# A change to a kernel

A Trainium2 kernel in Tile. Each change is traced through the code before it is run; then its result is given, and at the end why.

## The inputs

From the reference program:

~~~python
D_MODEL = 2048
BATCH = 1
SEQ = 256
DEPTH = 1
POOL_WINDOWS = (2, 4, 8, 16)
N_POOL_GROUPS = len(POOL_WINDOWS)
POOL_WIDTH = D_MODEL // 2
POOL_GROUP = POOL_WIDTH // N_POOL_GROUPS
HEAD_DIM = 128
ATTN_WIDTH = D_MODEL // 2
ATTN_HEADS = ATTN_WIDTH // HEAD_DIM
MOBA_BLOCK = 256
MOBA_TOPK = 3
Q_CHUNK = 64
IN_PROJ_WIDTH = POOL_WIDTH + 3 * ATTN_WIDTH + 2 * D_MODEL
N_GROUPS = 4
EXPERTS_PER_GROUP = 4
N_EXPERTS = N_GROUPS * EXPERTS_PER_GROUP
EXPERT_TOPK = 2
D_EXPERT = D_MODEL // 2
RMS_EPS = 1e-6
NEG_INF = -1e30
kernel_name = "hybrid_pool_moba_hmoe_block"
_drawn_inputs = setup_inputs
def setup_inputs(seed: int = 0) -> dict:
    key = jax.random.key(seed)
    ks = jax.random.split(key, 18)
    f32 = jnp.float32
    L = DEPTH
    def nrm(k, shape, scale):
        return jax.random.normal(k, shape, f32) * scale
    return {
        "x": nrm(ks[0], (BATCH, SEQ, D_MODEL), 1.0),
        "norm_mix": 1.0 + nrm(ks[1], (L, D_MODEL), 0.02),
        "w_in": nrm(ks[2], (L, D_MODEL, IN_PROJ_WIDTH), D_MODEL ** -0.5),
        "w_pool": nrm(ks[3], (L, N_POOL_GROUPS, POOL_GROUP, POOL_GROUP), POOL_GROUP ** -0.5),
        "pool_scale": 1.0 + nrm(ks[4], (L, POOL_WIDTH), 0.02),
        "w_branch_pool": nrm(ks[5], (L, POOL_WIDTH, D_MODEL), POOL_WIDTH ** -0.5),
        "w_branch_attn": nrm(ks[6], (L, ATTN_WIDTH, D_MODEL), ATTN_WIDTH ** -0.5),
        "w_out": nrm(ks[7], (L, D_MODEL, D_MODEL), D_MODEL ** -0.5),
        "norm_ffn": 1.0 + nrm(ks[8], (L, D_MODEL), 0.02),
        "w_r_group": nrm(ks[9], (L, D_MODEL, N_GROUPS), D_MODEL ** -0.5),
        "b_r_group": nrm(ks[10], (L, N_GROUPS), 0.01),
        "w_r_expert": nrm(ks[11], (L, N_GROUPS, D_MODEL, EXPERTS_PER_GROUP), D_MODEL ** -0.5),
        "b_r_expert": nrm(ks[12], (L, N_GROUPS, EXPERTS_PER_GROUP), 0.01),
        "w_gate": nrm(ks[13], (L, N_EXPERTS, D_MODEL, D_EXPERT), D_MODEL ** -0.5),
        "w_up": nrm(ks[14], (L, N_EXPERTS, D_MODEL, D_EXPERT), D_MODEL ** -0.5),
        "w_down": nrm(ks[15], (L, N_EXPERTS, D_EXPERT, D_MODEL), D_EXPERT ** -0.5),
        "norm_final": 1.0 + nrm(ks[16], (D_MODEL,), 0.02),
    }
def setup_inputs(seed=0):
    import zlib
    import numpy as np
    out = dict(_drawn_inputs(seed))
    spreads = {}
    factors = {'norm_mix': 4.903,
     'pool_scale': 2.81,
     'norm_ffn': 7.661,
     'b_r_group': 27.344,
     'b_r_expert': 22.725,
     'norm_final': 24.525}
    for name, (base, spread) in spreads.items():
        noise = np.random.default_rng([zlib.crc32(name.encode()), seed]).standard_normal(out[name].shape)
        drawn = base * np.exp(spread * noise) if base else spread * noise
        out[name] = __import__('jax').numpy.asarray(drawn.astype(out[name].dtype))
    for name, factor in factors.items():
        out[name] = (out[name] * factor).astype(out[name].dtype)
    return out
~~~

## The kernel

This version passes the check below.

~~~python
import math
from contextlib import ExitStack
import numpy as np
import concourse.bass as bass
import concourse.tile as tile
from concourse import mybir
from concourse._compat import with_exitstack
from concourse.bass import ds
F32 = mybir.dt.float32
F32R = mybir.dt.float32r
I32 = mybir.dt.int32
U32 = mybir.dt.uint32
BF16 = mybir.dt.bfloat16
AF = mybir.ActivationFunctionType
ALU = mybir.AluOpType
AX = mybir.AxisListType
PSUM = bass.MemoryType.PSUM
P = 128
D = 2048
S = 256
NT = S // P
KD = D // P
PW = 1024
HD = 128
NH = 8
NE = 16
NG = 4
DE = 1024
WINDOWS = (2, 4, 8, 16)
EPS = 1e-6
CAP = 64
NP = NE // 2
BIG = 1e30
KC = 4
CH = KC * 512
NRAW, NXW, NLW = 2, 5, 2
RW = 32
NBUSY = 40
NWARM = 18
@with_exitstack
def block_kernel(ctx, tc, A):
    nc = tc.nc
    out = A["out"]
    pe, act, dve, pool, sp = nc.tensor, nc.scalar, nc.vector, nc.gpsimd, nc.sync
    const = ctx.enter_context(tc.tile_pool(name="const", bufs=1))
    acc = const.tile([P, NT, D], F32, name="acc")
    ident = const.tile([P, P], F32, name="ident")
    tri = const.tile([P, 2, P], BF16, name="tri")
    iota = const.tile([P, CAP + 1], F32, name="iota")
    sel4 = const.tile([P, RW], F32, name="sel4")
    gmix = const.tile([P, KD], F32, name="gmix")
    gffn = const.tile([P, KD], F32, name="gffn")
    pscale = const.tile([P, 8], F32, name="pscale")
    br = const.tile([P, RW], F32, name="br")
    st = const.tile([P, 64], F32, name="st")
    halfc = const.tile([P, 2], F32, name="halfc")
    posm = const.tile([P, NT, NE], F32, name="posm")
    W = const.tile([P, NT, NE], F32, name="W")
    ovf = const.tile([P, 1], I32, name="ovf")
    gfin = const.tile([KD, P], F32, name="gfin")
    wraw = ctx.enter_context(tc.tile_pool(name="wraw", bufs=NRAW))
    ps = ctx.enter_context(tc.tile_pool(name="ps", bufs=2, space=PSUM))
    def pmm(shape=(P, 512), **k):
        return ps.tile(list(shape), F32, name="mm", bufs=4, **k)
    def ptp(shape=(P, 512)):
        return ps.tile(list(shape), F32, name="tp", bufs=2)
    def psc(shape=(P, 512)):
        return ps.tile(list(shape), F32, name="sc", bufs=2)
    act.dma_start(out=gmix, in_=A["norm_mix"])
    pool.memset(halfc, -0.5)
    def sum_eps(ssq, v):
        dve.tensor_reduce(v, ssq, AX.X, ALU.add)
        dve.tensor_scalar(v, v, 1.0 / D, EPS, ALU.mult, ALU.add)
    def rms(part, v0, rstd, k):
        v, y, z = (st[:, c + k:c + k + 1] for c in (40, 42, 44))
        pool.tensor_scalar(v, part, 1.0 / D, v0, ALU.mult, ALU.add)
        pool.tensor_tensor(y, v, halfc[:, 0:1], ALU.pow)
        pool.tensor_tensor(z, y, y, ALU.mult)
        pool.tensor_tensor(z, z, v, ALU.mult)
        pool.tensor_scalar(z, z, -0.5, 1.5, ALU.mult, ALU.add)
        pool.tensor_tensor(rstd, y, z, ALU.mult)
    d16 = [ctx.enter_context(tc.tile_pool(name=f"d16{i}", bufs=1, side="right")) for i in range(2)]
    dense = ctx.enter_context(ExitStack())
    dw, dn = (dense.enter_context(tc.tile_pool(name=n, bufs=2, side="right")) for n in ("dw", "dn"))
    astack = ExitStack()
    atp = astack.enter_context(tc.tile_pool(name="atp", bufs=2, side="right"))
    xstack = ExitStack()
    xp = xstack.enter_context(tc.tile_pool(name="xp", bufs=1))
    xp.tile([P, 24], F32, name="shift")
    xh = xp.tile([P, KD, S], F32R, name="xh")
    xl = xp.tile([P, KD, S], F32R, name="xl")
    dist = atp.tile([P, 384], F32, name="dist", bufs=1)
    warm = atp.tile([P, 256], BF16, name="warm", bufs=1)
    dve.memset(warm, 1.0)
    wps = psc((P, 256))
    for _ in range(NWARM):
        pe.matmul(wps, warm[:, 0:P], warm, start=True, stop=True)
    wr = dn.tile([P, KD, RW], F32, name="wr", bufs=1)
    def home(i, name, dtype, shape):
        return d16[i].tile(list(shape), dtype, name=name, tag="home", bufs=1)
    acts = [home(i, f"act{i}", F32, (P, 2, D)) for i in range(2)]
    def act8(i, a, b):
        return acts[i // 2][:, i % 2, 0:a * b].rearrange("p (a b) -> p a b", b=b)
    def t2(name, shape=(P, 512), dtype=F32):
        return dn.tile(list(shape), dtype, name=name, tag="t2", bufs=4)
    def split_raw(src, raw, parts, also=None):
        n = CH // parts
        for i in range(parts):
            c = slice(i * n, (i + 1) * n)
            sp.dma_start(out=raw[:, c], in_=src[:, c])
        res = []
        for h in range(2):
            wh = dw.tile([P, CH // 2], F32R, name="wh", bufs=2)
            wl = dw.tile([P, CH // 2], F32R, name="wl", bufs=2)
            m = min(n, CH // 2)
            for i in range(CH // 2 // m):
                c = slice(i * m, (i + 1) * m)
                o = slice(h * CH // 2 + i * m, h * CH // 2 + (i + 1) * m)
                act.copy(wh[:, c], raw[:, o])
                if also is not None:
                    also(2 * h + i)
                dve.tensor_tensor(wl[:, c], raw[:, o], wh[:, c].bitcast(F32), ALU.subtract)
            res.append((wh.rearrange("p (k n) -> p k n", n=512), wl.rearrange("p (k n) -> p k n", n=512)))
        return res
    def project(src, nchunk, stat, before=None, loaded=None, parts=1, after=None, also=None):
        res = [pmm() for _ in range(NT)]
        K = nchunk * KC
        for c in range(nchunk):
            if before is not None:
                before(c)
            if c % 2 == 0:
                raw = wraw.tile([P, 2 * CH], F32, name="raw")
            halves = split_raw(src[c], raw[:, c % 2 * CH:(c % 2 + 1) * CH], parts, also if c == 0 else None)
            if loaded is not None:
                loaded(c)
            def high(ki, t):
                k = c * KC + ki
                w = halves[ki // 2][0][:, ki % 2]
                pe.matmul(res[t], stat(0, k, t), w, start=(k == 0), stop=False)
                pe.matmul(res[t], stat(1, k, t), w, start=False, stop=False)
            def low(ki, t):
                k = c * KC + ki
                pe.matmul(res[t], stat(0, k, t), halves[ki // 2][1][:, ki % 2], start=False, stop=(k == K - 1))
            if after is not None and c == nchunk - 1:
                for t in range(NT):
                    for h in range(2):
                        for f in (high, low):
                            for ki in range(2):
                                f(2 * h + ki, t)
                    after(res, t)
            else:
                for h in range(2):
                    for f in (high, low):
                        for ki in range(2):
                            for t in range(NT):
                                f(2 * h + ki, t)
        return res
    rstd = st[:, 2:4]
    xt = [act8(1 + i, 8, S) for i in range(2)]
    def turned(k):
        return xt[k // 8][:, k % 8]
    def load_xt(c, eng, cuts):
        i = 0
        for j in cuts:
            eng.dma_start(out=xt[c // 2][:, 4 * c % 8 + i:4 * c % 8 + j], in_=A["x_t"][c, :, i:j])
            i = j
    def split_x(c, ks=range(4)):
        for k in (4 * c + i for i in ks):
            act.activation(xh[:, k], turned(k), AF.Copy, scale=gmix[:, k:k + 1])
            dve.scalar_tensor_tensor(xl[:, k], turned(k), gmix[:, k:k + 1], xh[:, k].bitcast(F32),
                                     op0=ALU.mult, op1=ALU.subtract)
    def x_first(c):
        if c == 0:
            load_xt(0, act, (1, 2, 4))
    def x_next(c):
        if c + 1 < 4:
            load_xt(c + 1, sp, (4,))
            split_x(c + 1)
    def rows(c):
        if c < NT:
            sp.dma_start(out=acc[:, c], in_=A["x"][c])
    def row_norm():
        for t in range(NT):
            for c in range(4):
                junk = t2("junk")
                act.activation(junk, acc[:, t, c * 512:(c + 1) * 512], AF.Square,
                               accum_out=st[:, 8 + 4 * t + c:9 + 4 * t + c])
            sum_eps(st[:, 8 + 4 * t:11 + 4 * t], st[:, 48 + t:49 + t])
            rms(st[:, 11 + 4 * t:12 + 4 * t], st[:, 48 + t:49 + t], rstd[:, t:t + 1], t)
    def xstat(part, k, t):
        return (xl if part else xh)[:, k, t * P:(t + 1) * P]
    win = A["w_in"]
    def in_block(nb, **kw):
        return project([win[nb, c] for c in range(4)], 4, xstat, **kw)
    band = act8(3, 4, 384)
    u = act8(0, NT, PW)
    r0 = in_block(0, before=x_first, loaded=x_next, parts=4, also=lambda i: split_x(0, (i,)))
    r1 = in_block(1, loaded=rows)
    row_norm()
    for b, r in enumerate((r0, r1)):
        for t in range(NT):
            act.activation(u[:, t, b * 512:(b + 1) * 512], r[t], AF.Copy, scale=rstd[:, t:t + 1])
    wpool = act8(1, 8, 256)
    def tables(c):
        if c == 0:
            sp.dma_start(out=ident, in_=A["c_ident"])
            sp.dma_start(out=pscale, in_=A["pool_scale"])
            sp.dma_start(out=wpool, in_=A["w_pool"].rearrange("p g k n -> p (g k) n"))
            sp.dma_start(out=band, in_=A["c_band"])
        if c == 2:
            sp.dma_start(out=dist, in_=A["c_dist"])
            sp.dma_start(out=iota, in_=A["c_iota"])
            trif = t2("trif", (P, 2, P))
            sp.dma_start(out=trif, in_=A["c_tri"])
            pool.tensor_copy(tri, trif)
            sp.dma_start(out=sel4, in_=A["c_sel"])
            sp.dma_start(out=gffn, in_=A["norm_ffn"])
            sp.dma_start(out=gfin, in_=A["norm_final"])
            sp.dma_start(out=wr, in_=A["w_r"])
            sp.dma_start(out=br, in_=A["b_r"].partition_broadcast(P))
    yph = xp.tile([P, 8, S], F32R, name="yph")
    ypl = xp.tile([P, 8, S], F32R, name="ypl")
    def pooled(g):
        mx = t2("mx", (P, 2, S))
        for j in range(2):
            c = 2 * g + j
            pm = psc((P, S))
            pe.matmul(pm, u[:, 0, c * P:(c + 1) * P], band[:, g, 0:256], start=True, stop=False)
            pe.matmul(pm[:, P:S], u[:, 1, c * P:(c + 1) * P], band[:, g, 256:384], start=False, stop=True)
            act.copy(mx[:, j], pm)
        for j in range(2):
            c = 2 * g + j
            pm = psc((P, S))
            for kk in range(2):
                pe.matmul(pm, wpool[:, 2 * g + kk, j * P:(j + 1) * P], mx[:, kk], start=(kk == 0), stop=(kk == 1))
            act.activation(yph[:, c], pm, AF.Copy, scale=pscale[:, c:c + 1])
            dve.scalar_tensor_tensor(ypl[:, c], pm, pscale[:, c:c + 1], yph[:, c].bitcast(F32),
                                     op0=ALU.mult, op1=ALU.subtract)
    kT = act8(2, NH, S)
    v = act8(3, NT, PW)
    for dst, b0 in ((kT, 4), (None, 2)):
        for b in range(2):
            r = in_block(b0 + b, loaded=tables if b0 + b == 4 else None)
            if b0 + b == 4:
                for g in range(4):
                    pooled(g)
            if b0 == 2 and b == 0:
                dst = qT = act8(1, NH, S)
            elif b0 == 2:
                dst = qT
            for t in range(NT):
                tmp = t2("qk")
                act.activation(tmp, r[t], AF.Copy, scale=rstd[:, t:t + 1])
                tp = ptp((P, 4, P))
                for h in range(4):
                    pe.transpose(tp[:, h], tmp[:, h * P:(h + 1) * P], ident)
                dve.tensor_copy(dst[:, 4 * b:4 * b + 4, t * P:(t + 1) * P], tp)
    for b in range(2):
        r = in_block(6 + b)
        for t in range(NT):
            act.activation(v[:, t, b * 512:(b + 1) * 512], r[t], AF.Copy, scale=rstd[:, t:t + 1])
    oh = xp.tile([P, NH, S], F32R, name="oh")
    ol = xp.tile([P, NH, S], F32R, name="ol")
    scale = HD ** -0.5
    for h in range(NH):
        slope = 2.0 ** (-8.0 * (h + 1) / NH)
        sc = psc((P, 384))
        pe.matmul(sc[:, 0:P], qT[:, h, 0:P], kT[:, h, 0:P], start=True, stop=True)
        pe.matmul(sc[:, P:384], qT[:, h, P:S], kT[:, h, :], start=True, stop=True)
        a = atp.tile([P, 384], F32, name="att", bufs=3)
        dve.scalar_tensor_tensor(a, dist, -slope / scale, sc, op0=ALU.mult, op1=ALU.add)
        sm = atp.tile([P, 8], F32, name="sm", bufs=4)
        dve.tensor_reduce(sm[:, 0:1], a[:, 0:P], AX.X, ALU.max)
        dve.tensor_reduce(sm[:, 1:2], a[:, P:384], AX.X, ALU.max)
        dve.tensor_scalar(sm[:, 2:4], sm[:, 0:2], -scale, None, ALU.mult)
        act.activation(a[:, 0:P], a[:, 0:P], AF.Exp, bias=sm[:, 2:3], scale=scale, accum_out=sm[:, 4:5])
        act.activation(a[:, P:384], a[:, P:384], AF.Exp, bias=sm[:, 3:4], scale=scale, accum_out=sm[:, 5:6])
        dve.reciprocal(sm[:, 6:8], sm[:, 4:6])
        dve.tensor_scalar(a[:, 0:P], a[:, 0:P], sm[:, 6:7], None, ALU.mult)
        dve.tensor_scalar(a[:, P:384], a[:, P:384], sm[:, 7:8], None, ALU.mult)
        tp = ptp((P, 384))
        pe.transpose(tp[:, 0:P], a[:, 0:P], ident)
        pe.transpose(tp[:, P:S], a[:, P:S], ident)
        pe.transpose(tp[:, S:384], a[:, S:384], ident)
        pt = atp.tile([P, 384], F32, name="pt", bufs=2)
        act.copy(pt, tp)
        po = psc((P, S))
        pe.matmul(po, v[:, 0, h * HD:(h + 1) * HD], pt[:, 0:S], start=True, stop=False)
        pe.matmul(po[:, P:S], v[:, 1, h * HD:(h + 1) * HD], pt[:, S:384], start=False, stop=True)
        act.copy(oh[:, h], po)
        dve.tensor_tensor(ol[:, h], po, oh[:, h].bitcast(F32), ALU.subtract)
    astack.close()
    pool.tensor_tensor(wr, wr, gffn.unsqueeze(2).to_broadcast([P, KD, RW]), ALU.mult)
    mT2 = [home(i, f"mT{i}", F32R, (P, 2, 2, KC, S)) for i in range(2)]
    mT = [mT2[j // 2][:, j % 2] for j in range(4)]
    for j in range(4):
        gates = []
        for b0 in (8, 12):
            r = in_block(b0 + j)
            gs = []
            for t in range(NT):
                g_ = t2("gate")
                act.activation(g_, r[t], AF.Sigmoid, scale=rstd[:, t:t + 1])
                gs.append(g_)
            gates.append(gs)
        for bi, (wb, (hi, lo)) in enumerate(((A["w_bp"], (yph, ypl)), (A["w_ba"], (oh, ol)))):
            r = project([wb[j, c] for c in range(2)], 2,
                        lambda part, k, t: (lo if part else hi)[:, k, t * P:(t + 1) * P])
            for t in range(NT):
                dve.tensor_tensor(gates[bi][t], gates[bi][t], r[t], ALU.mult)
        for t in range(NT):
            dve.tensor_tensor(gates[0][t], gates[0][t], gates[1][t], ALU.add)
        for c in range(2):
            tp = ptp((P, 2, S))
            for i in range(2):
                for t in range(NT):
                    pe.transpose(tp[:, i, t * P:(t + 1) * P],
                                 gates[0][t][:, (2 * c + i) * P:(2 * c + i + 1) * P], ident)
            hi, lo = (mT[j][:, p_, 2 * c:2 * c + 2] for p_ in range(2))
            act.copy(hi, tp)
            dve.tensor_tensor(lo, tp, hi.bitcast(F32), ALU.subtract)
    xstack.close()
    moe = ctx.enter_context(ExitStack())
    w2p = moe.enter_context(tc.tile_pool(name="w2p", bufs=NXW, reuse_waits="tile"))
    W3 = ["w30", "w31"]
    ring = ["w2"] * NXW + ["w30"] + ["raw"] * NRAW + ["w31"]
    pools = {"w2": w2p, "raw": wraw}
    names = iter(["w2"] * NXW + ["w4", "w30", "raw", "raw", "w31", "w5"] + ring * 40)
    def slot(names):
        nm = next(names)
        if nm in W3:
            return home(W3.index(nm), nm, F32, (P, 2, CH))
        return pools[nm].tile([P, 2, CH], F32, name=nm)
    def order(get):
        for fh in range(2):
            for m in ("w_gate", "w_up"):
                for c in range(4):
                    yield get(m, fh, c)
        for nb in range(4):
            for c in range(2):
                yield get("w_down", nb, c)
    class Stream:
        def __init__(self, srcs, names, halved=0):
            self.srcs, self.names, self.halved, self.ready, self.n = list(srcs), names, halved, [], 0
        def load(self, count, eng=sp):
            for _ in range(count):
                t_, src = slot(self.names), self.srcs[self.n]
                self.n += 1
                n = 1 if self.n <= len(self.srcs) - self.halved else 2
                for h in range(n):
                    c = slice(h * CH // n, (h + 1) * CH // n)
                    eng.dma_start(out=t_[:, :, c], in_=src[..., c])
                self.ready.append(t_.rearrange("p e (k n) -> p e k n", k=KC))
        def take(self):
            if not self.ready:
                self.load(1)
            return self.ready.pop(0)
    main = Stream((s_ for p_ in range(NP) for s_ in order(lambda m, i, c: A[m][p_, i, c])), names, halved=1)
    r2 = st[:, 4:6]
    rt = moe.enter_context(tc.tile_pool(name="rt", bufs=1))
    L = rt.tile([P, NT, RW], F32, name="L")
    gm = rt.tile([P, NT, 8], F32, name="gm")
    gi = rt.tile([P, NT, 8], U32, name="gi")
    em = rt.tile([P, NT, NE], F32, name="em")
    e8 = rt.tile([P, NT, 8], F32, name="e8")
    ei = rt.tile([P, NT, 8], U32, name="ei")
    fi = rt.tile([P, NT, 4], F32, name="fi")
    sel = rt.tile([P, NT, 4], F32, name="sel")
    ex = rt.tile([P, NT, 4], F32, name="ex")
    sm = rt.tile([P, 8, NT], F32, name="rsm")
    M = rt.tile([P, NT, NE], BF16, name="M")
    lgs = dn.tile([P, NT, P], F32, name="lgs", bufs=1)
    def residual(res, t, nb):
        a = acc[:, t, nb * 512:(nb + 1) * 512]
        dve.tensor_tensor(a, a, res[t], ALU.add)
        junk = t2("junk")
        act.activation(junk, a, AF.Square, accum_out=st[:, 8 + 4 * t + nb:9 + 4 * t + nb])
        if nb == 2:
            sum_eps(st[:, 8 + 4 * t:11 + 4 * t], st[:, 48 + t:49 + t])
        if nb == 3:
            rms(st[:, 11 + 4 * t:12 + 4 * t], st[:, 48 + t:49 + t], r2[:, t:t + 1], t)
    def turn(t, nb):
        a = acc[:, t, nb * 512:(nb + 1) * 512]
        tp = ptp((P, 4, P))
        x2 = t2("x2", (P, 4, P))
        for i in range(4):
            pe.transpose(tp[:, i], a[:, i * P:(i + 1) * P], ident)
        act.copy(x2[:, 0:2], tp[:, 0:2])
        (dve.tensor_copy if nb == 3 else act.copy)(x2[:, 2:4], tp[:, 2:4])
        lg = psc((P, P))
        for i in range(4):
            pe.matmul(lg[i * RW:(i + 1) * RW], wr[:, 4 * nb + i], x2[:, i], start=True, stop=True)
        if nb == 0:
            dve.tensor_copy(lgs[:, t], lg)
        else:
            dve.tensor_tensor(lgs[:, t], lgs[:, t], lg, ALU.add)
    def logits(t):
        lgp = ptp((P, RW))
        pe.matmul(lgp, lgs[:, t], sel4, start=True, stop=True)
        dve.scalar_tensor_tensor(L[:, t], lgp, r2[:, t:t + 1], br, op0=ALU.mult, op1=ALU.add)
    def route(t):
        dve.max(gm[:, t], L[:, t, 0:8])
        dve.max_index(gi[:, t], gm[:, t], L[:, t, 0:8])
        dve.tensor_copy(fi[:, t, 0:1], gi[:, t, 0:1])
        dve.tensor_scalar(sel[:, t], iota[:, 0:4], fi[:, t, 0:1], -BIG, ALU.not_equal, ALU.mult)
        dve.tensor_tensor(em[:, t].rearrange("p (g e) -> p g e", e=4),
                          L[:, t, 8:24].rearrange("p (g e) -> p g e", e=4),
                          sel[:, t].unsqueeze(2).to_broadcast([P, 4, 4]), ALU.add)
        dve.max(e8[:, t], em[:, t])
        dve.max_index(ei[:, t], e8[:, t], em[:, t])
        dve.tensor_copy(fi[:, t, 1:3], ei[:, t, 0:2])
        dve.tensor_scalar(M[:, t], iota[:, 0:NE], fi[:, t, 1:2], None, ALU.is_equal)
        dve.scalar_tensor_tensor(M[:, t], iota[:, 0:NE], fi[:, t, 2:3], M[:, t], op0=ALU.is_equal, op1=ALU.add)
    def place(t):
        pp = psc((P, 512))
        for i in range(t + 1):
            pe.matmul(pp[:, 0:NE], tri[:, 0 if i == t else 1], M[:, i], start=(i == 0), stop=(i == t))
        dve.tensor_tensor(posm[:, t], pp[:, 0:NE], M[:, t], ALU.mult)
    w4stack = ExitStack()
    pools["w4"] = w4stack.enter_context(tc.tile_pool(name="w4", bufs=1, reuse_waits="tile"))
    busy = rt.tile([P, 256], BF16, name="busy")
    spare = []
    sums = [[f() for _ in range(NT)] for f in (psc, ptp, pmm, pmm)]
    early = {2: 2, 4: 1, 6: 1, 8: 1, 10: 1, 12: 1}
    for n in range(16):
        j, nb = n // 4, n % 4
        if n % 2 == 0:
            raw = wraw.tile([P, 2 * CH], F32, name="raw")
        halves = split_raw(A["w_out"][nb, j], raw[:, n % 2 * CH:(n % 2 + 1) * CH], 1)
        if n % 2 == 1:
            main.load(early.get(n - 1, 0))
        def product(part, low, ki, t):
            pe.matmul(sums[nb][t], mT[j][:, part, ki, t * P:(t + 1) * P], halves[ki // 2][low][:, ki % 2],
                      start=(j == 0 and ki == 0 and not (part or low)), stop=(j == 3 and ki == 3 and low == 1))
        def products(h, t):
            for part, low in ((0, 0), (1, 0), (0, 1)):
                for ki in (2 * h, 2 * h + 1):
                    product(part, low, ki, t)
        if n < 15:
            for h in range(2):
                if n < 14:
                    for ki in (2 * h, 2 * h + 1):
                        for t in range(NT):
                            product(0, 0, ki, t)
                            product(1, 0, ki, t)
                    for ki in (2 * h, 2 * h + 1):
                        for t in range(NT):
                            product(0, 1, ki, t)
                else:
                    for t in range(NT):
                        products(h, t)
                        turn(t, h)
            if j == 3:
                for t in range(NT):
                    residual(sums[nb], t, nb)
        else:
            for t in range(NT):
                for h in range(2):
                    products(h, t)
                    if t == 0:
                        turn(h, 2)
                residual(sums[nb], t, nb)
                turn(t, nb)
                logits(t)
                if t == 0:
                    act.copy(busy, acc[:, 0, 3 * 512:3 * 512 + 256])
                    spare.append(sums[nb][0])
    for f in (route, place):
        for t in range(NT):
            f(t)
    dense.close()
    main.load(3)
    mp = moe.enter_context(tc.tile_pool(name="mp", bufs=2, side="right", reuse_waits="tile"))
    w5stack = ExitStack()
    pools["w5"] = w5stack.enter_context(tc.tile_pool(name="w5", bufs=1, side="right", reuse_waits="tile"))
    main.load(1)
    def combine():
        dve.tensor_scalar(sm[:, 0], gm[:, :, 0], -1.0, None, ALU.mult)
        dve.tensor_tensor(sm[:, 2], e8[:, :, 1], e8[:, :, 0], ALU.subtract)
        for t in range(NT):
            act.activation(ex[:, t], L[:, t, 0:4], AF.Exp, bias=sm[:, 0, t:t + 1], accum_out=sm[:, 1, t:t + 1])
        act.activation(sm[:, 3], sm[:, 2], AF.Exp)
        dve.scalar_tensor_tensor(sm[:, 4], sm[:, 3], 1.0, sm[:, 1], op0=ALU.add, op1=ALU.mult)
        dve.reciprocal(sm[:, 5], sm[:, 4])
        dve.tensor_tensor(sm[:, 6], sm[:, 5], sm[:, 3], ALU.mult)
        for t in range(NT):
            dve.tensor_scalar(W[:, t], iota[:, 0:NE], fi[:, t, 1:2], sm[:, 5, t:t + 1], ALU.is_equal, ALU.mult)
            dve.tensor_scalar(em[:, t], iota[:, 0:NE], fi[:, t, 2:3], sm[:, 6, t:t + 1], ALU.is_equal, ALU.mult)
        dve.tensor_tensor(W, W, em, ALU.add)
        cnt = ptp((P, 512))
        for t in range(NT):
            pe.matmul(cnt[:, 0:NE], tri[:, 1], M[:, t], start=(t == 0), stop=(t == NT - 1))
        dve.tensor_reduce(sm[:, 7, 0:1], cnt[:, 0:NE], AX.X, ALU.max)
        dve.tensor_copy(ovf, sm[:, 7, 0:1])
    mp2 = None
    h2 = []
    def keep():
        w5stack.close()
        p_ = moe.enter_context(tc.tile_pool(name="h2p", bufs=1, side="right", reuse_waits="tile"))
        for t in range(NT):
            h2.append(p_.tile([P, D], F32, name=f"h2{t}"))
            for c in range(2):
                act.activation(h2[t][:, c * 1024:(c + 1) * 1024], acc[:, t, c * 1024:(c + 1) * 1024], AF.Copy,
                               scale=r2[:, t:t + 1])
    def experts(stream, pcol, wcols, base, first=False, done=None, ends=None):
        nonlocal mp2
        G = mp.tile([P, NT, P], F32, name="G", bufs=1)
        for t in range(NT):
            pc = pcol(t)
            if base:
                pcb = mp.tile([P, 2], F32, name="pcb", bufs=2)
                dve.tensor_scalar(pcb, pc, -float(base), None, ALU.add)
                pc = pcb
            dve.tensor_tensor(G[:, t].rearrange("p (e s) -> p e s", e=2),
                              iota[:, 1:].unsqueeze(1).to_broadcast([P, 2, CAP]),
                              pc.unsqueeze(2).to_broadcast([P, 2, CAP]), ALU.is_equal)
        xg = mp.tile([P, KD, P], F32, name="xg", bufs=1)
        Gs = G
        if first:
            Gs = mp.tile([P, NT, P], F32, name="scat", bufs=1)
            for t in range(NT):
                dve.tensor_scalar(Gs[:, t], G[:, t], r2[:, t:t + 1], None, ALU.mult)
        def tokens(t, k):
            return acc[:, t, k * P:(k + 1) * P] if first else h2[t][:, k * P:(k + 1) * P]
        def gather(g):
            tp = ptp((P, 2, P))
            for t in range(NT):
                for i in range(2):
                    k = 2 * g + i
                    pe.matmul(tp[:, i], tokens(t, k), Gs[:, t], start=(t == 0 and i == 0),
                              stop=(t == NT - 1 and i == 1))
            dve.tensor_tensor(xg[:, 2 * g:2 * g + 2], tp,
                              gffn[:, 2 * g:2 * g + 2].unsqueeze(2).to_broadcast([P, 2, P]), ALU.mult)
        def mac(dst, lhs, k0, first, last, meanwhile=None):
            ws = stream.take()
            for ki in range(KC):
                if meanwhile is not None and ki % 2 == 0:
                    meanwhile((k0 + ki) // 2)
                for e in range(2):
                    pe.matmul(dst[e * CAP:(e + 1) * CAP], lhs[:, k0 + ki, e * CAP:(e + 1) * CAP], ws[:, e, ki],
                              start=(first and ki == 0), stop=(last and ki == KC - 1))
        def gather_next(g):
            for n in ((1,), (), (2, 3), (4,), (5,), (6,), (7,), ())[g]:
                gather(n)
        gather(0)
        for fh in range(2):
            pa, pu = pmm(), pmm()
            for dst in (pa, pu):
                for c in range(4):
                    mac(dst, xg, 4 * c, c == 0, c == 3, gather_next if fh == 0 and dst is pa else None)
                    if first and fh == 0 and dst is pa and c == 0:
                        for _ in range(NBUSY):
                            pe.matmul(spare[0][:, 0:256], tri[:, 0], busy, start=True, stop=True)
                if fh == 0 and dst is pa:
                    if first:
                        combine()
                    sct = ptp((P, 512))
                    for t in range(NT):
                        pe.transpose(sct[:, t * P:(t + 1) * P], G[:, t], ident)
                    sc = mp.tile([P, NT, P], F32R, name="scat", bufs=1)
                    act.copy(sc, sct[:, 0:S].rearrange("p (t n) -> p t n", t=NT))
                    wp_ = ptp((P, 512))
                    for t in range(NT):
                        pe.matmul(wp_[:, 0:2], G[:, t], wcols(t), start=(t == 0), stop=(t == NT - 1))
                    wsl = mp.tile([P, 1], F32, name="wsl")
                    act.copy(wsl[0:CAP], wp_[0:CAP, 0:1])
                    act.copy(wsl[CAP:P], wp_[CAP:P, 1:2])
                if fh == 1 and dst is pa and first:
                    keep()
            if mp2 is None:
                w4stack.close()
                mp2 = moe.enter_context(tc.tile_pool(name="mp2", bufs=1, reuse_waits="tile"))
            if fh == 0:
                hT = mp2.tile([P, 8, P], F32, name="hT")
            sg = mp2.tile([P, 512], F32, name="sg")
            act.activation(sg, pa, AF.Sigmoid)
            dve.tensor_tensor(sg, sg, pa, ALU.mult)
            dve.tensor_tensor(sg, sg, pu, ALU.mult)
            tp = ptp((P, 4, P))
            for i in range(4):
                pe.transpose(tp[:, i], sg[:, i * P:(i + 1) * P], ident)
            act.copy(hT[:, 4 * fh:4 * fh + 4], tp)
        for nb in range(4):
            if ends is not None and nb == 0:
                for t in range(NT):
                    ends.append(pmm())
                    pe.matmul(ends[t], ident, acc[:, t, 1536:], start=True, stop=False)
            py = pmm()
            end = ends is not None and nb == 3
            for c in range(2):
                mac(py, hT, 4 * c, c == 0, c == 1)
            if end:
                yh, yl = (mp2.tile([P, 512], F32R, name="y", bufs=2) for _ in range(2))
                act.activation(yh, py, AF.Copy, scale=wsl[:, 0:1])
                dve.scalar_tensor_tensor(yl, py, wsl[:, 0:1], yh.bitcast(F32), op0=ALU.mult, op1=ALU.subtract)
                for y in (yh, yl):
                    for t in range(NT):
                        pe.matmul(ends[t], sc[:, t], y, start=False, stop=(y is yl))
                for t in range(NT):
                    done(t, nb, ends[t])
                return
            y = mp2.tile([P, 512], F32, name="y", bufs=2)
            act.activation(y, py, AF.Copy, scale=wsl[:, 0:1])
            for t in range(NT):
                pt = psc()
                pe.matmul(pt, sc[:, t].bitcast(F32), y, start=True, stop=True)
                a = acc[:, t, nb * 512:(nb + 1) * 512]
                dve.tensor_tensor(a, a, pt, ALU.add)
                if done is not None:
                    done(t, nb, a)
    def pair(p_, **kw):
        experts(main, lambda t: posm[:, t, 2 * p_:2 * p_ + 2], lambda t: W[:, t, 2 * p_:2 * p_ + 2],
                0, p_ == 0, **kw)
    r3 = st[:, 6:8]
    part = [st[:, 20 + i:21 + i + 4 * (NT - 1):4] for i in range(4)]
    def broad(o):
        for nb in range(4):
            gb = ptp()
            for i in range(4):
                k = 4 * nb + i
                pe.matmul(gb[:, i * P:(i + 1) * P], ident[0:KD, k:k + 1].to_broadcast([KD, P]), gfin, start=True, stop=True)
            act.copy(o[:, 0, nb * 512:(nb + 1) * 512], gb)
    def block(o, nb, sums):
        c = slice(nb * 512, (nb + 1) * 512)
        for t in range(NT):
            junk = mp2.tile([P, 512], F32, name="sg")
            act.activation(junk, sums[t], AF.Square, accum_out=st[:, 20 + 4 * t + nb:21 + 4 * t + nb])
        for t in (1, 0):
            dve.tensor_tensor(o[:, t, c], sums[t], o[:, 0, c], ALU.mult)
        if nb == 2:
            dve.tensor_tensor(st[:, 50:52], part[0], part[1], ALU.add)
            dve.tensor_tensor(st[:, 50:52], st[:, 50:52], part[2], ALU.add)
            dve.tensor_scalar(st[:, 50:52], st[:, 50:52], 1.0 / D, EPS, ALU.mult, ALU.add)
    def finish(o):
        v, y, z = (st[:, c:c + 2] for c in (40, 42, 44))
        dve.scalar_tensor_tensor(v, part[3], 1.0 / D, st[:, 50:52], op0=ALU.mult, op1=ALU.add)
        pool.tensor_tensor(y, v, halfc, ALU.pow)
        dve.tensor_tensor(z, y, y, ALU.mult)
        dve.scalar_tensor_tensor(z, z, -0.5, v, op0=ALU.mult, op1=ALU.mult)
        dve.scalar_tensor_tensor(r3, z, 1.5, y, op0=ALU.add, op1=ALU.mult)
        for t in range(NT):
            for c0, c1 in ((0, 512), (512, 1024), (1024, 2048)) if t == 0 else ((0, 1024), (1024, 2048)):
                a = o[:, t, c0:c1]
                if t == 1 and c0 == 0:
                    act.activation(a, a, AF.Copy, scale=r3[:, t:t + 1])
                else:
                    dve.tensor_scalar(a, a, r3[:, t:t + 1], None, ALU.mult)
                sp.dma_start(out=out[t, :, c0:c1], in_=a)
    for p_ in range(NP - 1):
        pair(p_)
    ends, sums = [], []
    o = slot(names)
    broad(o)
    def done(t, nb, a):
        sums.append(a)
        if t == NT - 1:
            block(o, nb, sums[-NT:])
    pair(NP - 1, done=done, ends=ends)
    finish(o)
    for t in range(NT):
        act.copy(acc[:, t, 1536:], ends[t])
    nmax = nc.values_load(ovf[0:1, 0:1], min_val=0, max_val=S)
    with tc.If(nmax > CAP):
        with tc.For_i(0, NP, 1) as i:
            pc2 = mp.tile([P, NT, 2], F32, name="pc2", bufs=1)
            wc2 = mp.tile([P, NT, 2], F32, name="wc2", bufs=1)
            for t in range(NT):
                dve.tensor_copy(pc2[:, t], posm[:, t, ds(i * 2, 2)])
                dve.tensor_copy(wc2[:, t], W[:, t, ds(i * 2, 2)])
            for base in range(CAP, S, CAP):
                srcs = order(lambda m, a, c: A[m][ds(i, 1), a, c])
                experts(Stream(srcs, iter(W3 * 12)), lambda t: pc2[:, t], lambda t: wc2[:, t], base)
        o = slot(iter(W3))
        broad(o)
        for nb in range(4):
            block(o, nb, [acc[:, t, nb * 512:(nb + 1) * 512] for t in range(NT)])
        finish(o)
    moe.close()
def _constants():
    c = {}
    c["c_ident"] = np.eye(P, dtype=np.float32)
    tri = np.zeros((P, 2, P), np.float32)
    tri[:, 0] = np.triu(np.ones((P, P), np.float32))
    tri[:, 1] = 1.0
    c["c_tri"] = tri
    c["c_iota"] = np.tile(np.arange(CAP + 1, dtype=np.float32), (P, 1))
    c["c_sel"] = np.tile(np.eye(RW, dtype=np.float32), (P // RW, 1))
    t = np.arange(S)
    d = (t[:, None] - t[None, :]).astype(np.float32)
    d[d < 0] = BIG
    c["c_dist"] = np.concatenate([d[:P, :P], d[P:, :]], axis=1)
    band = np.zeros((P, 4, 384), np.float32)
    for g, w in enumerate(WINDOWS):
        m = np.zeros((S, S), np.float32)
        for q in range(S):
            lo = max(0, q - w + 1)
            m[lo:q + 1, q] = np.float32(1.0) / np.float32(min(q + 1, w))
            m[q, q] -= np.float32(1.0)
        band[:, g, 0:256] = m[:P, :]
        band[:, g, 256:384] = m[P:, P:]
    c["c_band"] = band
    return c
def _layout(i):
    a = {k: np.asarray(v) for k, v in i.items()}
    o = {}
    def blocks(w, k, n):
        return np.ascontiguousarray(w.reshape(k // KC, KC, P, n, 512).transpose(3, 0, 2, 1, 4)).reshape(n, k // KC, P, CH)
    def eblocks(w, k, n):
        e = w.shape[0]
        return np.ascontiguousarray(w.reshape(e // 2, 2, k // KC, KC, P, n, 512).transpose(0, 5, 2, 4, 1, 3, 6)).reshape(
            e // 2, n, k // KC, P, 2, CH)
    o["x"] = a["x"].reshape(NT, P, D)
    o["x_t"] = np.ascontiguousarray(o["x"].reshape(S, 4, 4, P).transpose(1, 3, 2, 0))
    o["w_in"] = blocks(a["w_in"][0], KD, 16)
    o["w_bp"] = blocks(a["w_branch_pool"][0], 8, 4)
    o["w_ba"] = blocks(a["w_branch_attn"][0], 8, 4)
    o["w_out"] = blocks(a["w_out"][0], KD, 4)
    o["w_gate"] = eblocks(a["w_gate"][0], KD, 2)
    o["w_up"] = eblocks(a["w_up"][0], KD, 2)
    o["w_down"] = eblocks(a["w_down"][0], 8, 4)
    o["w_pool"] = np.ascontiguousarray(a["w_pool"][0].reshape(4, 2, P, 256).transpose(2, 0, 1, 3))
    for n, src in (("norm_mix", "norm_mix"), ("norm_ffn", "norm_ffn"), ("pool_scale", "pool_scale")):
        o[n] = np.ascontiguousarray(a[src][0].reshape(-1, P).T)
    wr = np.zeros((D, RW), np.float32)
    wr[:, 0:4] = a["w_r_group"][0]
    wr[:, 8:24] = a["w_r_expert"][0].transpose(1, 0, 2).reshape(D, NE)
    o["w_r"] = np.ascontiguousarray(wr.reshape(KD, P, RW).transpose(1, 0, 2))
    br = np.zeros(RW, np.float32)
    br[0:4] = a["b_r_group"][0]
    br[4:8] = -3e38
    br[8:24] = a["b_r_expert"][0].reshape(NE)
    o["b_r"] = br
    o["norm_final"] = a["norm_final"].reshape(KD, P)
    o.update(_constants())
    return {k: np.ascontiguousarray(v) for k, v in o.items()}
def kernel(**inputs):
    import concourse.bacc as bacc
    from concourse.bass_utils import run_bass_kernel_spmd
    arrays = _layout(inputs)
    nc = bacc.Bacc("TRN2", target_bir_lowering=False, num_devices=1)
    aps, feed = {}, {}
    for name, a in arrays.items():
        feed[f"in_{name}"] = a
        aps[name] = nc.dram_tensor(f"in_{name}", a.shape, mybir.dt.from_np(a.dtype), kind="ExternalInput").ap()
    aps["out"] = nc.dram_tensor("out_0", (NT, P, D), F32, kind="ExternalOutput").ap()
    with tile.TileContext(nc) as tc:
        block_kernel(tc, aps)
    r = run_bass_kernel_spmd(nc, [feed], core_ids=[0])
    return r.results[0]["out_0"].reshape(1, S, D)
~~~

## The check

Each version is built for the chip and then run in the instruction-level simulator with its race detector on. The run must end, and the outputs must be finite and agree with the reference within bounds. A version can fail by a data race, a semaphore race, a deadlock, NaN or inf, wrong values, a read of memory that it has not written, or a refusal by the build. The simulator fills memory that was never written with NaN and refuses most reads of bytes that still belong to an earlier tile. Tile gives a tile its slot at its first write; tiles of one tag take their slots in the order in which the code first writes them, while other ready work may be reordered; a deadlock over slots is found when the kernel is built.

## Change 1, to the kernel above

~~~diff
--- before.py
+++ after.py
@@ -33,7 +33,7 @@
 BIG = 1e30
 KC = 4
 CH = KC * 512
-NRAW, NXW, NLW = 2, 5, 2
+NRAW, NXW, NLW = 2, 6, 2
 RW = 32
 NBUSY = 40
 NWARM = 18
@@ -57,7 +57,6 @@
     posm = const.tile([P, NT, NE], F32, name="posm")
     W = const.tile([P, NT, NE], F32, name="W")
     ovf = const.tile([P, 1], I32, name="ovf")
-    gfin = const.tile([KD, P], F32, name="gfin")
     wraw = ctx.enter_context(tc.tile_pool(name="wraw", bufs=NRAW))
     ps = ctx.enter_context(tc.tile_pool(name="ps", bufs=2, space=PSUM))
     def pmm(shape=(P, 512), **k):
@@ -215,7 +214,6 @@
             pool.tensor_copy(tri, trif)
             sp.dma_start(out=sel4, in_=A["c_sel"])
             sp.dma_start(out=gffn, in_=A["norm_ffn"])
-            sp.dma_start(out=gfin, in_=A["norm_final"])
             sp.dma_start(out=wr, in_=A["w_r"])
             sp.dma_start(out=br, in_=A["b_r"].partition_broadcast(P))
     yph = xp.tile([P, 8, S], F32R, name="yph")
@@ -421,7 +419,7 @@
     busy = rt.tile([P, 256], BF16, name="busy")
     spare = []
     sums = [[f() for _ in range(NT)] for f in (psc, ptp, pmm, pmm)]
-    early = {2: 2, 4: 1, 6: 1, 8: 1, 10: 1, 12: 1}
+    early = {2: 3, 4: 1, 6: 1, 8: 1, 10: 1, 12: 1}
     for n in range(16):
         j, nb = n // 4, n % 4
         if n % 2 == 0:
@@ -493,6 +491,7 @@
         dve.tensor_reduce(sm[:, 7, 0:1], cnt[:, 0:NE], AX.X, ALU.max)
         dve.tensor_copy(ovf, sm[:, 7, 0:1])
     mp2 = None
+    gf = []
     h2 = []
     def keep():
         w5stack.close()
@@ -570,6 +569,8 @@
             if mp2 is None:
                 w4stack.close()
                 mp2 = moe.enter_context(tc.tile_pool(name="mp2", bufs=1, reuse_waits="tile"))
+                gf.append(mp2.tile([KD, P], F32, name="gfin"))
+                sp.dma_start(out=gf[0], in_=A["norm_final"])
             if fh == 0:
                 hT = mp2.tile([P, 8, P], F32, name="hT")
             sg = mp2.tile([P, 512], F32, name="sg")
@@ -618,7 +619,7 @@
             gb = ptp()
             for i in range(4):
                 k = 4 * nb + i
-                pe.matmul(gb[:, i * P:(i + 1) * P], ident[0:KD, k:k + 1].to_broadcast([KD, P]), gfin, start=True, stop=True)
+                pe.matmul(gb[:, i * P:(i + 1) * P], ident[0:KD, k:k + 1].to_broadcast([KD, P]), gf[0], start=True, stop=True)
             act.copy(o[:, 0, nb * 512:(nb + 1) * 512], gb)
     def block(o, nb, sums):
         c = slice(nb * 512, (nb + 1) * 512)
@@ -737,7 +738,7 @@
     import concourse.bacc as bacc
     from concourse.bass_utils import run_bass_kernel_spmd
     arrays = _layout(inputs)
-    nc = bacc.Bacc("TRN2", target_bir_lowering=False, num_devices=1)
+    nc = bacc.Bacc("TRN2", target_bir_lowering=False, num_devices=1, dynamic_dma_scratch_size=1024)
     aps, feed = {}, {}
     for name, a in arrays.items():
         feed[f"in_{name}"] = a
~~~

### Trace

1. The diff, hunk by hunk.
- `NXW` 5 to 6: the slots of pool `w2p` (tag `w2`), `ring`, and the head of `names`.
- `gfin` leaves the `const` pool: a `[KD, P]` F32 tile, 512 B per partition.
- The DMA of `norm_final` in `tables(2)` is removed from the SP queue.
- `early[2]` 2 to 3: one more `main.load` during the `w_out` loop.
- A new empty list `gf`.
- On first creation of `mp2`: a tile `gfin` `[16, 128]` F32 in `mp2`, and an SP DMA into it.
- `broad` reads `gf[0]` as the moving operand of its matmuls.
- `Bacc` gets `dynamic_dma_scratch_size=1024`.

2. Do the early loads still match the name sequence? `slot` draws from `names`, now `["w2"]*6 + ["w4","w30","raw","raw","w31","w5"] + ring*40`. `main.load(early.get(n - 1, 0))` runs at odd n.
- n=3: 3 loads, w2, w2, w2.
- n=5, 7, 9: w2 each, six in total.
- n=11: w4. n=13: w30. n=15: `early.get(14, 0)` is 0.

Before the change the sequence was 2+1+1+1 = five w2, then w4 at n=11 and w30 at n=13. The w4 and w30 loads fall on the same trips. After `dense.close()`, `main.load(3)` takes raw, raw, w31. `pools["w5"]` is then created and `main.load(1)` takes w5. No name is drawn before its pool exists, and no `raw` slot is drawn while the `w_out` loop still needs it.

3. Is w30 safe at n=13? It is `home(0, ...)`, the slot of `mT2[0]`, which holds j=0 and j=1. Its last reader is `product` at n=7. The write is traced after that read and Tile orders it. `w31` shares with `mT2[1]`, read until n=15, and is loaded after the loop.

4. Can slots deadlock in the steady state? Twelve chunks are preloaded, previously eleven. `take` loads only when `ready` is empty, so from chunk 13 on each load is followed directly by its own `mac`.
- Chunk 13 is `ring[0]` = w2. It needs a free w2 slot, and chunks 1 to 6 were consumed by the first six `mac` calls.
- The ring has 6+1+2+1 = 10 names, with six w2 for six slots, two raw for `NRAW` = 2, and one each for the home slots.

Every slot requested has a previous tenant whose readers are all traced earlier. No cycle forms.

5. Do w4 and w5 close after their last use? w4 is chunk 7, read in `pu` c=2 at fh=0 (chunks 1 to 4 are gate, 5 to 8 are up). `w4stack.close()` comes after the `dst` loop of fh=0. w5 is now chunk 12, the gate chunk c=3 of fh=1 (chunks 9 to 12). `keep()` with `w5stack.close()` runs under `if fh == 1 and dst is pa and first`, after the `for c in range(4)` loop. Chunk 12 is the last `mac` of that loop, so the close follows its read with nothing to spare. Chunk 13 is loaded in `pu`, into w2.

6. Which slot does `o = slot(names)` get? The stream has 8 × (16+8) = 192 chunks. After 7 pairs 168 names are drawn, so `o` has index 168. In the ring that is (168−12) mod 10 = 6, and `ring[6]` is `"w30"`. Before it was (168−11) mod 9 = 4, a w2 slot, which left four others free. This changes the picture: w30 is `home(0)` with `bufs=1`, and `o` is written by `broad`, then read by `block` and `finish` until after the last pair.

7. Does the last pair ask for w30 again? It draws indices 169 to 192. Index 178 gives (178−12) mod 10 = 6, `"w30"`, and 188 does too. Index 178 is the tenth chunk of pair 7, gate c=1 at fh=1. Its DMA `eng.dma_start(out=t_[:, :, c], ...)` is the first write of a new tile with tag `home` in `d16[0]`, one slot.
- `o` took that slot at `act.copy(o[:, 0, ...], gb)` in `broad`, which the code writes first.
- `o` is released only after its last accessor, `sp.dma_start(out=out[t, :, c0:c1], in_=a)` in `finish(o)`.
- `finish` needs `r3`, which needs `part[3]`, which needs `block(o, 3, ...)`, `ends`, `py`, `hT` from fh=1, `pa`, and so the `mac` on chunk 178.

Chunk 178 waits for the release of `o`, and that release waits for chunk 178. Tiles of one tag are first written in code order, so the scheduler cannot hand the slot to chunk 178 ahead of `o`. The cycle holds on every schedule, and a deadlock over slots is found at build. Step 4's closure holds only for the weight chunks of pairs 0 to 6.

8. Cross-check against the passing code. There `o` held one of five w2 slots while pair 7 cycled through the other four, each freed by its own `mac`. w30 came up at ring position 5 and was free. The modulus is what kept that version alive.

9. The moved `gfin`. It is written by the SP DMA at fh=0 of pair 0 and first read in `broad` after pair 6, then again inside `tc.If`. The tag `gfin` is used once, `mp2` lives until `moe.close()`, and all 16 × 128 values are written. The operand is SBUF F32 starting at partition 0, like `ident[0:KD, ...]`. No unwritten read arises. For data, the removed DMA carried only the wait of its own readers.

10. Space. One more w2 slot is `[P, 2, CH]` F32 = 2 × 2048 × 4 = 16384 B per partition. The Trainium skill, page SBUF — State Buffer, gives 224 KiB per partition with 16 KiB kept for the SWDGE descriptor scratch. Read as bytes, 1024 frees 15360 B, and `gfin` frees 512 B: 15872 B against 16384 B, so 512 B must come from existing slack.
- While `dense` is open, in KiB: `wraw` 32, `d16` 32, `dw` 32, `dn` t2 8 + wr 2 + lgs 1, `w2p` 96, `w4` 16, `acc` 16. That makes 235, above 224, so `w2p` and `w4` seem not to fit.
- Recount for the passing code: 219, above its 208. `wh`/`wl` are `CH // 2` × 4 B = 4 KiB each, two bufs each, so `dw` is 16, not 32. `acc` is 2 × 2048 × 4 = 16 KiB, as counted. The corrected sum is 219 KiB = 224256 B new, 203 old.
- The limit is about 229376 − 1024 = 228352 B, leaving about 4,000 B. The small tiles: ident 512, tri 512, iota 260, sel4 128, gmix 64, gffn 64, pscale 32, br 128, st 256, halfc 8, posm 128, W 128, ovf 4 = 2224 B; `rt` 256+64+64+128+64+64+32+32+32+64+64+512 = 1376 B. The total is 3600 B before padding, under about 4,000.

The fit is narrow, and the padding and the unit of the argument are not in the printed lines.

11. The smaller scratch matters only to DMAs from the GpSimd queue. All `dma_start` calls are on `sp` or `act`.

12. Weighing. The slot cycle of step 7 is certain: `o` lands on the single-slot `w30` and pair 7 needs that slot before `o` can be released. A refusal for space is possible but the byte sum comes out inside the limit. The forecast is a deadlock found when the kernel is built.

Verdict before the run: it deadlocks (chance of passing: 4 in 100).

### Result

The version deadlocked.

~~~text
DeadlockException: Deadlock detected!
Tile w30_7014 (needed by I-7015, InstDMACopy from kernel.py::350) is waiting for a slot of tag 'home' of pool 'd160' (bufs=1); all of that tag's slots are held by w30_6821.
Tile mm_7098 (needed by I-7101, InstMatmult from kernel.py::539) is waiting for a slot of tag 'mm' (without tag= or offset=, a tile's tag is its name) of pool 'ps' (bufs=4); all of that tag's slots are held by mm_7002, mm_7003, mm_7094, mm_7096.
Tile raw_7169 (needed by I-7170, InstDMACopy from kernel.py::350) is waiting for a slot of tag 'raw' (without tag= or offset=, a tile's tag is its name) of pool 'wraw' (bufs=2); all of that tag's slots are held by raw_7024, raw_7034.
If the tiles on a line above must be live at the same time, raise bufs= for their tag or give some of them another tag.
  line 747, in kernel: with tile.TileContext(nc) as tc:
~~~

## Trying a fix

Step 7 found this fault: `w30_6821` is `o`, drawn at index 168, and `w30_7014` with its DMA I-7015 is chunk 178, waiting for the single `home` slot of pool `d160`. The `mm_7098` and `raw_7169` lines are consequences. The repair must put a `w2` name at `ring[6]`.

~~~diff
--- before.py
+++ after.py
@@ -322,5 +322,5 @@
     w2p = moe.enter_context(tc.tile_pool(name="w2p", bufs=NXW, reuse_waits="tile"))
     W3 = ["w30", "w31"]
-    ring = ["w2"] * NXW + ["w30"] + ["raw"] * NRAW + ["w31"]
+    ring = ["w2"] * (NXW - 1) + ["w30", "w2"] + ["raw"] * NRAW + ["w31"]
     pools = {"w2": w2p, "raw": wraw}
     names = iter(["w2"] * NXW + ["w4", "w30", "raw", "raw", "w31", "w5"] + ring * 40)
~~~

The ring still has ten names, six of them `w2`, but `ring[6]` is now `w2`. So `o` keeps one of six `w2` slots and the last pair cycles through five, each freed by its own `mac`. It draws `w30` at indices 177 and 187, where no long-lived tile holds it. The twelve early names stay. Space remains narrow, yet the failing build was stopped only in the last pair; numerics and the moved `gfin` are the remaining risk. Chance of passing: 88 in 100.

The patched version passed the check.

The pass confirms that the wait of `o` was the only fault the check finds; the patched version was not run on a chip. The patch cures the fault and keeps every line of the change; it alters only the order inside `ring`, on a line that the change had left alone. The try's "must" was too strict: a `raw` name at `ring[6]` would by the same rule also have left `o` a slot to spare, since `raw` has two. `o` now takes one of the six `w2` slots from the last pair's weights. The order of `ring` has to be counted again whenever `NXW`, `NRAW` or the head of `names` changes.

## Why change 1 failed

The deciding rule is the check's and is confirmed by the build: tiles of one tag are first written in code order, and a tag whose slots are all held blocks the next first write. A tile whose release depends on a later tile of its own tag therefore needs a tag with a slot to spare; in straight code, outside any `If` or loop, a one-slot tag is safe for a tile whose tag is not requested again before its last use. In the passing kernel (168−11) mod 9 = 4 put `o` in `w2`, with four slots left to cycle.

On a chip. The build stops while the instructions are being ordered, so no program exists and nothing reaches a chip.

The trace in hindsight. Steps 6 and 7 decided it, and they hold.

Step 4's "No cycle forms" is false for the last pair, and so is the sentence before it, because the tenant ahead of chunk 178 is `o`, which `finish` uses later; step 7 narrowed both to pairs 0 to 6. Step 10's first sums, 235 KiB for the change and 219 KiB for the passing code, counted `dw` as 32 KiB and were false; the step itself corrected them to 219 and 203.

Step 10 also rested on the unit of `dynamic_dma_scratch_size` and on padding, neither of which is printed. The patched version changes no tile size and passed, so the change's layout fits, and the moved `gfin` of step 9 passed with it. The trace named no second certain fault, and the run showed none.

To carry over. When the length of a cyclic list of slot names changes, recompute which name each long-lived tile drawn from that list receives. If its tag is requested again before the tile's last use, check that another slot of the tag comes free, or that this last use does not depend on the new tile.
